# A change to a kernel

A Trainium2 kernel in raw Bass. Each change is traced through the code before it is run; then its result is given, and at the end why.

## The inputs

From the reference program:

~~~python
D_MODEL = 1024
BATCH = 1
SEQ = 1024
DEPTH = 1
D_MIX = D_MODEL
SSM_WIDTH = D_MIX // 2
SSM_GROUP = 16
SSM_GROUPS = SSM_WIDTH // SSM_GROUP
SSM_STATE = 64
MLA_HEADS = 4
QK_NOPE = 128
QK_ROPE = 64
QK_DIM = QK_NOPE + QK_ROPE
V_HEAD = 128
MLA_WIDTH = MLA_HEADS * V_HEAD
Q_LORA = 256
KV_LORA = 128
PLE_DIM = 256
ROPE_THETA = 10000.0
Q_BLOCK = 128
LN_EPS = 1e-5
RMS_EPS = 1e-6
DT_MIN = 1e-3
DT_MAX = 1e-1
MAX_POS_OFFSET = 4096
DEEPNORM_ALPHA = (2 * DEPTH) ** 0.25
DEEPNORM_BETA = (8 * DEPTH) ** -0.25
IN_SPLITS = (SSM_WIDTH, SSM_WIDTH, Q_LORA, KV_LORA, QK_ROPE, MLA_WIDTH)
D_IN = sum(IN_SPLITS)
IN_SPLIT_POINTS = tuple(int(v) for v in np.cumsum(IN_SPLITS)[:-1])
GRID_W = 64
HEAD_DIM = 64
N_HEADS_DIL = 8
N_HEADS_NA = 8
WIDTH_DIL = N_HEADS_DIL * HEAD_DIM
WIDTH_NA = N_HEADS_NA * HEAD_DIM
DIL_PATTERNS = ((128, 1), (512, 4), (2048, 16))
QUERY_BLOCK = 64
NA_ROWS_MAX = 8
NA_COLS = 16
T5_BUCKETS = 32
T5_MAX_DISTANCE = 1024
D_FF = 2816
CONV_WIDTH = 3
def setup_inputs(seed=0):
    out = dict(first_inputs(seed))
    for name, value in second_inputs(seed + 1).items():
        if name != "x":
            out[name + "_2"] = value
    return out
def setup_inputs(seed=0):
    import zlib
    import numpy as np
    out = dict(_drawn_inputs(seed))
    spreads = {}
    factors = {'a_re': 64.0,
     'a_im': 64.0,
     'log_dt': 64.0,
     'b_re': 64.0,
     'b_im': 64.0,
     'c_re': 64.0,
     'c_im': 64.0,
     'b_glu': 8.0,
     'q_norm_g': 8.0,
     'kv_norm_g': 8.0,
     'g_mix_2': 8.0,
     'g_ffn_2': 3.758,
     'conv_b_2': 8.0,
     'g_final_2': 2.704}
    for name, (base, spread) in spreads.items():
        noise = np.random.default_rng([zlib.crc32(name.encode()), seed]).standard_normal(out[name].shape)
        drawn = base * np.exp(spread * noise) if base else spread * noise
        out[name] = __import__('jax').numpy.asarray(drawn.astype(out[name].dtype))
    for name, factor in factors.items():
        out[name] = (out[name] * factor).astype(out[name].dtype)
    return out
~~~

## The kernel

This version passes the check below. Parts that the changes do not touch are left out, as marked.

~~~python
import math
from contextlib import ExitStack
import numpy as np
import concourse.bass as bass
from concourse import mybir
F32 = mybir.dt.float32
I32 = mybir.dt.int32
F32R = mybir.dt.float32r
ALU = mybir.AluOpType
ACT = mybir.ActivationFunctionType
P = 128
SEQ = 1024
# ... lines 13 to 15 left out
PAGE = 1024
RING = 4
# ... lines 18 to 21 left out
GROUPS, GC, STATE = 32, 16, 64
PAIRS = GROUPS // 2
STEP = P // GC
CHUNKS = SEQ // STEP
# ... lines 26 to 29 left out
_TWO_PI = 2 * math.pi
TP1 = float(np.float32(round(_TWO_PI * 2 ** 9) / 2 ** 9))
TP2 = float(np.float32(round((_TWO_PI - TP1) * 2 ** 22) / 2 ** 22))
TP3 = float(np.float32(_TWO_PI - TP1 - TP2))
# ... lines 34 to 43 left out
ONE_COUNT = {"kv_tile": ("z_tile", 16), "q_tile": ("z_tile", 28), "qr_tile": ("z_tile", 32), "glu_tile": ("z_tile", 34),
             "wo_tile": ("z_tile", 38), "pg_tile": ("z_tile", 46),
             "kv_free": ("z_free", 16), "q_free": ("z_free", 28), "yg_ready": ("z_free", 32), "glu_sig": ("z_free", 36), "pp_out0": ("p_weight_landed", 16),
             "c_low": ("x_low", 8), "k_low": ("x_low", 11), "q_low": ("x_low", 15),
             "gm_high": ("win_high", 16), "x_whole": ("win_high", 20), "u_high": ("win_high", 28)}
def program(nc, t, out):
    with ExitStack() as ctx:
        sems = {}
        def S(name):
            name = ONE_COUNT.get(name, (name, 0))[0]
            if name not in sems:
                sems[name] = ctx.enter_context(nc.semaphore(name))
            return sems[name]
        def T(name, n):
            return S(name), ONE_COUNT[name][1] + n if name in ONE_COUNT else n
# ... lines 59 to 71 left out
        def page(a, n=1, off=0):
            return cols(a * PAGE + off, (a + n) * PAGE + off)
        def pages(a, n):
            return page(a, n).rearrange("p (k t) -> p k t", k=n)
        def two(b):
            return ps[:, b:b + 2, :].rearrange("p a b -> p (a b)")
# ... lines 78 to 80 left out
        rope_c = sb("rope_c", 2)
# ... lines 82 to 94 left out
            return vec[:, a + k:a + k + 1]
        def VV(name):
            a, n = VEC[name]
            return vec[:, a:a + n]
        ring = pages(0, RING)
# ... lines 100 to 106 stand in the diff
        CKV = page(22)
        KR = page(23)
        GM = pages(24, 4)
        UU = page(28, 4).rearrange("p (g n) -> p g n", g=GROUPS)
        TMPA = page(28, 2)
# ... lines 112 to 114 left out
        GSB = TM[0:GC]
# ... lines 116 to 122 left out
        KNH, KNL = rounded_pages("k_high", 36, 4), rounded_pages("k_low", 8, 4)
        QRS = rounded_pages("q_rot_parts", 32, 4)
        KRH, KRL = rounded_pages("k_rot_high", 44, 1)[0], rounded_pages("k_rot_low", 46, 1)[0]
        VT = pages(40, 4).rearrange("p k (a d) -> p (k a) d", a=2)
        CM = page(45)
        COS, SIN = page(48), page(49)
        OBUF = [page(12 + i).rearrange("p (k d) -> p k d", k=8) for i in range(2)]
        PP = pages(28, FT)
        PT_FIRST, W_PP, PP_FIRST, X_SUM = pages(20, 2), pages(22, 2), (pages(12, 4), pages(40, 4)), page(27)
        X2, X2_SUM = pages(42, FT), page(15)
# ... lines 133 to 138 left out
        y_dram = nc.dram_tensor("ssm_out_by_step", (P, GROUPS, CHUNKS), F32, kind="Internal").ap()
        K2 = pages(20, 4)
        V2 = page(24, 4).rearrange("p (k d) -> p k d", k=8)
        OAT = pages(28, 4)
        DQ, DK, DVT = pages(28, 4), pages(24, 4), pages(38, 4)
# ... lines 144 to 147 left out
        QN2, ONT = pages(12, 4), pages(16, 4)
# ... lines 149 to 154 left out
        VTR = pages(16, 4)
        MRG, GT = pages(20, FT), pages(38, 2)
        U2_G, P1_G, U3_G, S2_G = (cols(40 * PAGE + BANK * k, 40 * PAGE + BANK * (k + 1)) for k in range(4))
        ACTV, UPB, UPC = pages(20, 6), pages(38, 2), pages(18, 2)
# ... lines 159 to 164 left out
        HV, HV2, H4 = pages(24, FT), pages(20, FT), pages(16, 4)
        X3, X4 = pages(12, FT), pages(4, FT)
# ... lines 167 to 178 left out
        RING_LOW = rounded_pages("w_in_low", 0, RING)
        IN_LOW = [RING_LOW[b % RING] for b in IN_BLOCK]
# ... lines 181 to 243 left out
        ACT_STEP = {"w_pp_high0": 1, "w_pp_high1": 2, "c_ready": 3, "dt_ready": 4, "mag_ready": 5, "sin_ready": 7,
# ... lines 245 to 305 left out
        def attention_dve(dve, A, bufs, items, per_turn, turns, scale, before):
            SBUF, PTB = bufs
            n, step, used = len(items), 0, 0
            for what in steps_of(items, per_turn, turns):
                if what is not None:
                    pair = two(2 * (used % 2))
# ... lines 312 to 335 left out
                if 0 <= j < n:
# ... lines 337 to 343 left out
                    dve.tensor_copy(PTB[j % 2][:, 0:h], two(4)[:, 0:h]).then_inc(S(f"{A}_pt_dve"), 1)
# ... lines 345 to 351 left out
        def attention_act(act, A, bufs, items, scale):
            SBUF, PTB = bufs
            n = len(items)
            for i in range(n + LAG):
# ... lines 356 to 364 left out
                if 0 <= j < n:
                    w = items[j][2]
                    if w > P:
# ... lines 368 to 371 left out
                        act.activation(PTB[j % 2][:, BANK:BANK + h], two(4)[:, BANK:BANK + h], ACT.Copy)\
                            .then_inc(S(f"{A}_pt_act"), 1)
        def scores_used(items, per_turn, turns, i):
            return [w for w in steps_of(items, per_turn, turns) if w is not None].index(i) + 1
        NSB = 3
        BUFS_1 = ([page(20), page(22), page(21)], [page(47), page(23)])
        BUFS_2 = ([page(32), page(33), page(34)], [page(35), page(36)])
# ... lines 379 to 385 stand in the diff
                    wide = 256 if qb == 0 else 768 if qb == 4 else w
                    for c0 in range(0, wide, BANK):
                        c1 = min(wide, c0 + BANK)
                        sc.append((c0, c1, QNH[h][:, q], KNH[h][:, c0:c1], True, False))
                        sc.append((c0, c1, QNH[h][:, q], KNL[h][:, c0:c1], False, False))
                        sc.append((c0, c1, QNL[h][:, q], KNH[h][:, c0:c1], False, False))
                        sc.append((c0, c1, QRS[h][:, q], KRH[:, c0:c1], False, False))
                        sc.append((c0, c1, QRS[h][:, q], KRL[:, c0:c1], False, True))
                    items.append((sc, CM[:, SEQ - w:SEQ], w,
                                  lambda k, h=h: VT[:, k, h * P:(h + 1) * P], P,
                                  OBUF[h % 2][:, qb, :]))
# ... lines 397 to 662 left out
        def norm_pe(pe, N, kts, src, ones_, centered, T, ready=None, parts=FT):
# ... lines 664 to 670 left out
            for k in range(kts):
                pe.wait_ge(S("norm_square"), tiles_to(N, k + 1))
                sum_tiles(pe, 2, ones_, T[k % 2], k == 0, k == kts - 1).then_inc(S("norm_square_used"), 1)
# ... lines 674 to 761 left out
        def squares_act(act, N, kts, src, epscol, centered, T):
# ... lines 763 to 768 left out
            act.wait_ge(S("norm_square_used"), tiles_to(N, kts))
# ... lines 770 to 784 left out
        def rstd_dve(dve, N, kts, src, centered, T, between=None):
# ... lines 786 to 822 left out
        def latent_spread_pe(pe, N):
# ... lines 824 to 826 left out
            else:
                pe.wait_ge(S("ssm_ps_read"), 24)
# ... lines 829 to 845 left out
        def latent_low_dve(dve, i):
            x, _, gain = latent(i)
            dve.wait_ge(S("norm_ready"), tiles_to("kv_norm", i + 1))
            dve.scalar_tensor_tensor(C_LOW[i], x, gain, C_HIGH[i].bitcast(F32), ALU.mult, ALU.subtract)\
                .then_inc(S("c_low"), 1)
# ... lines 851 to 879 left out
        def embed_pe(pe):
            def first_ready(n, s):
                if s == 0 and n != 1:
                    pe.wait_ge(S("dve_step"), DVE_STEP["p_high0" if n == 0 else "p_low0"])
                if s in (0, 2) and n == 0:
                    pe.wait_ge(S("act_step"), ACT_STEP["w_pp_high0"] + s // 2)
# ... lines 886 to 888 left out
            pe.wait_ge(S("dve_step"), DVE_STEP["p_low1"])
# ... lines 890 to 900 left out
            pe.wait_ge(S("act_step"), ACT_STEP["w_pp_high2"])
# ... lines 902 to 914 left out
        def in_high(act, i):
            act.wait_ge(S(f"w_landed{IN_BLOCK[i] % RING}"), 16 * (IN_BLOCK[i] // RING + 1))
            if 4 <= i < 8:
                act.wait_ge(S("z_tile"), i - 3)
# ... lines 919 to 922 left out
            elif i == 11:
                act.wait_ge(S("z_tile"), 10)
            elif i in (12, 13):
                act.wait_ge(S("ssm_ps"), 16)
            elif i >= 14:
                act.wait_ge(S("z_tile"), i - 1)
            act.activation(IN_HIGH[i], ring[:, IN_BLOCK[i] % RING, :], ACT.Copy).then_inc(S("win_high"), 1)
        def embed_act(act):
# ... lines 931 to 942 left out
            act.activation(pp_piece(W_PP_HIGH, 2), pp_piece(W_PP, 2), ACT.Copy).then_inc(S("act_step"), 1)
# ... lines 944 to 998 left out
        K_BANK = (5, 0, 2, 5)
        TEMPS_3 = (page(12), page(13), page(14))
        BLOCKS_WIN = 32
        B_UKV, B_UQ, B_GLU = 32, 33, 35
# ... lines 1003 to 1120 left out
        def down_slot(d):
            return (B_DOWN + d) % RING
# ... lines 1123 to 1128 left out
        def down_landed(d):
            slot = down_slot(d)
            return S(f"w_landed{slot}"), 16 * (len(range(slot, B_DOWN, RING)) +
# ... lines 1132 to 1147 left out
        def _(sp):
            def load(b, q, src, cols=PAGE):
                sp.dma_start(ring[:, b % RING, 0:cols], src).then_inc(S(f"w_landed{b % RING}"), 16)
            def tile_of(w, m):
                return (w[bass.ds(m, 1)].rearrange("a p n -> (a p) n"), w.shape[2])
# ... lines 1153 to 1164 left out
            for i in range(IN_FIRST):
                load(i, None, *tile_of(t["w_in"], IN_ORDER[i]))
# ... lines 1167 to 1169 left out
            def former_used(b):
                if b - RING in ADA_BLOCKS:
                    sp.wait_ge(S("ada_used"), ADA_BLOCKS.index(b - RING) + 1)
                else:
                    sp.wait_ge(S("win_low_used"), IN_BLOCK.index(b - RING) + 1)
            for b in [4, 5, 6, 7] + [x for j in range(8, 28, 2) for x in (j + 1, j)] + list(range(28, B_UKV)):
                former_used(b)
                if b in ADA_BLOCKS:
# ... lines 1178 to 1186 stand in the diff
                o = b - RING
                if o < B_WOUT:
                    return "w_used", o + 1
                if KINDS[o - B_WOUT] == "summed":
                    X = UP if o >= B_UP else OUT if o >= B_WOUT2 else GATES
# ... lines 1192 to 1194 left out
            def stage(b0, per, its, srcs):
                for j, (src, cols) in enumerate(srcs(0)):
                    name, count = slot_free(b0 + j)
                    sp.wait_ge(S(name), count)
                    load(b0 + j, None, src, cols)
                if its > 1:
                    kinds = KINDS[b0 - B_WOUT:b0 - B_WOUT + per]
                    more = {"w_split": kinds.count("split"), "raw_used": kinds.count("raw")}
                    with sp.Fori(1, its) as i:
                        for j, (src, cols) in enumerate(srcs(i)):
                            name, count = slot_free(b0 + per + j)
                            sp.wait_ge(S(name), i * more[name] + (count - more[name]))
                            load(b0 + j, None, src, cols)
            def ada_blocks(w, ada0):
                return lambda i: [x for j in range(4) for x in (tile_of(w, i * 4 + j),
                                                                tile_of(t["w_ada"], i * 4 + (ada0 + j)))]
            stage(B_WOUT, 8, 2, ada_blocks(t["w_out"], 16))
            for x in PG_ORDER:
                stage(B_WPG + x, 1, 1, lambda i: [tile_of(t["w_ada"], 24 + x // 2) if x % 2 else tile_of(t["w_pg"], x // 2)])
            stage(B_V1, 4, 1, lambda i: [tile_of(t["w_v_dil"], b) for b in range(4)])
# ... lines 1215 to 1225 left out
            stage(B_V2, 4, 1, lambda i: [tile_of(t["w_v_na"], b) for b in range(4)])
# ... lines 1227 to 1253 left out
            for n in range(N_GATES):
                stage(B_MERGE + 2 * n, 2, 1, lambda i: [tile_of(t["w_gates"], 2 * n + j) for j in range(2)])
# ... lines 1256 to 1258 left out
            def branch_block(m):
                stage(B_BRANCH + m, 1, 1, lambda i: [tile_of(t["w_branch"], m)])
# ... lines 1261 to 1286 left out
            for d in range(4 * DOWN_PAIRS):
# ... lines 1288 to 1294 left out
                else:
                    sp.wait_ge(*down_freed(d - RING))
# ... lines 1297 to 1315 left out
        def _(pool):
            def ada_sum(a):
                b = ADA_BLOCKS[a]
                x = ring[:, b % RING, :]
                pool.wait_ge(S(f"w_landed{b % RING}"), 16 * (b // RING + 1))
# ... lines 1321 to 1328 left out
            def in_low(i):
                pool.wait_ge(S("win_high"), i + 1)
                pool.tensor_tensor(IN_LOW[i], ring[:, IN_BLOCK[i] % RING, :], IN_HIGH[i].bitcast(F32), ALU.subtract)\
                    .then_inc(S("win_split"), 1)
            for i in range(3):
                pool.wait_ge(S("act_step"), ACT_STEP[f"w_pp_high{i}"])
# ... lines 1335 to 1340 left out
            pool.wait_ge(S("act_step"), ACT_STEP["c_ready"])
# ... lines 1342 to 1345 left out
            def gather(s):
                pool.dma_start(UU[s * GC:(s + 1) * GC, :, :],
                               x_dram.rearrange("(g c) t -> c g t", c=GC)[:, :, s * CHUNKS:(s + 1) * CHUNKS])\
                    .then_inc(S("u_landed"), 16)
            for i in range(6, N_IN):
# ... lines 1351 to 1353 left out
                if i == 9:
                    pool.wait_ge(S("z_tile"), 8)
                    pool.memset(TM, 0.0).then_inc(S("pool_step"), 1)
                in_low(i)
                if i == 6:
                    pool.wait_ge(S("x_in_dram"), 16)
                    pool.wait_ge(S("dve_step"), DVE_STEP["w_table"])
# ... lines 1361 to 1364 left out
                if i == 14:
                    pool.wait_ge(S("dve_step"), DVE_STEP["g_skip"])
                    for s in range(1, STEP):
                        pool.dma_start(TM[s * GC:(s + 1) * GC, :, s * GC:P], GSB[:, :, 0:P - s * GC])\
                            .then_inc(S("tm_landed"), 16)
            ada_sum(12)
            pool.wait_ge(S("dve_step"), DVE_STEP["states_ready"])
# ... lines 1372 to 1374 left out
            ada_sum(15)
            def u_low(i):
                raw = (B_UKV, B_UQ, B_UQ + 1)[i] % RING
                pool.wait_ge(S("act_step"), ACT_STEP["ukv_high"] + i)
                pool.tensor_tensor(RING_LOW[raw], ring[:, raw, :], U_HIGH[i].bitcast(F32), ALU.subtract)\
# ... lines 1380 to 1399 stand in the diff
            pool.wait_ge(*T("kv_tile", 12))
            pool.dma_start(GS, silu_dram[0:4].rearrange("k p t -> p k t")).then_inc(S("silu_back"), 16)
            pool.wait_ge(*T("qr_tile", 2))
            pool.dma_start(GM, silu_dram[4:8].rearrange("k p t -> p k t")).then_inc(S("silu_back"), 16)
            pool.memset(zero[:], 0.0).then_inc(S("pool_step"), 1)
# ... lines 1405 to 1413 left out
            def split(b, i=0, per=0):
                n, more = nth(b), KINDS[b - B_WOUT:b - B_WOUT + per].count("split")
                pool.wait_ge(S(f"w_landed{b % RING}"), i * (16 * per // RING) + 16 * (b // RING + 1))
# ... lines 1417 to 1427 left out
                raw = ring[:, b % RING, :]
# ... lines 1429 to 1485 left out
            def gate_first(u):
                at, n = slice((u - 22) % 4 * 256, (u - 22) % 4 * 256 + 256), nth(B_MERGE)
                raw = ring[:, B_MERGE % RING, at]
                if u == 22:
                    pool.wait_ge(S("na_scores_read"), 32)
                    pool.wait_ge(S(f"w_landed{B_MERGE % RING}"), 16 * (B_MERGE // RING + 1))
# ... lines 1492 to 1500 left out
            def split_sums(X, free):
                split0 = parts_before(X)
                for s, (n, p) in enumerate(X.order):
# ... lines 1504 to 1508 left out
                    if p == 1:
                        second = X.base + 2 * n + 1
                        pool.wait_ge(S(f"w_landed{second % RING}"), 16 * (second // RING + 1))
# ... lines 1512 to 1535 left out
        def _(act):
# ... lines 1537 to 1539 left out
            act.activation(pp_piece(W_PP_HIGH, 0), pp_piece(W_PP, 0), ACT.Copy).then_inc(S("act_step"), 1)
            act.wait_ge(S("p_weight_landed"), 16)
            act.activation(pp_piece(W_PP_HIGH, 1), pp_piece(W_PP, 1), ACT.Copy).then_inc(S("act_step"), 1)
            act.wait_ge(S("vec_landed"), 32)
            act.activation(csilu[:], VV("c"), ACT.Silu).then_inc(S("act_step"), 1)
            act.activation(sm(3), sm(2), ACT.Exp).then_inc(S("act_step"), 1)
            act.wait_ge(S("dve_step"), DVE_STEP["dt_are"])
            act.activation(sm(6), sm(4), ACT.Exp).then_inc(S("act_step"), 1)
            act.wait_ge(S("dve_step"), DVE_STEP["theta_reduced"])
            act.activation(sm(7), sm(5), ACT.Sin).then_inc(S("act_step"), 1)
            act.activation(sm(8), sm(5), ACT.Sin, scale=0.5).then_inc(S("act_step"), 1)
# ... lines 1551 to 1555 left out
            act.dma_start(dsk[0:GC, :], t["dsk"]).then_inc(S("consts_landed"), 16)
            act.dma_start(rope_c[:], t["rope_c"]).then_inc(S("consts_landed"), 16)
            embed_act(act)
            in_high(act, 3)
            def z(tile, dst, func):
                act.wait_ge(S("z_tile"), tile + 1)
# ... lines 1562 to 1592 left out
            act.wait_ge(S("dve_step"), DVE_STEP["cp_table"])
            for x in range(8):
                act.wait_ge(S("ssm_ps"), x + 1)
                act.activation(PW[:, 2 * x:2 * x + 2, :, :].rearrange("p q i n -> p (q i n)"),
                               ps[:, 5 + x % 2, :], ACT.Copy).then_inc(S("ssm_ps_read"), 1)
# ... lines 1598 to 1600 left out
            for x in range(16, 24):
                q4, i = (x - 16) // 2, x % 2
                act.wait_ge(S("ssm_ps"), x - 7)
                act.activation(SS[:, i, 4 * q4:4 * q4 + 4, :].rearrange("p q n -> p (q n)"),
                               ps[:, 5 + x % 2, :], ACT.Copy).then_inc(S("ssm_ps_read"), 1)
# ... lines 1606 to 1609 left out
            for x in range(8, 16):
                r, odd = (x - 8) // 2, x % 2
                act.wait_ge(S("ssm_ps"), x + 9)
                act.activation(GSB[:, 8 * r + odd:8 * r + 8:2, :],
                               ps[0:GC, 5 + x % 2, :].rearrange("p (g n) -> p g n", g=4), ACT.Copy)\
                    .then_inc(S("ssm_ps_read"), 1)
# ... lines 1616 to 1623 left out
            act.wait_ge(S("dve_step"), DVE_STEP["g_skip"])
# ... lines 1625 to 1631 left out
            act.wait_ge(S("dve_step"), DVE_STEP["states_ready"])
# ... lines 1633 to 1637 left out
            def u_high(i):
                b = (B_UKV, B_UQ, B_UQ + 1)[i]
                act.wait_ge(S(f"w_landed{b % RING}"), 16 * (b // RING + 1))
                act.activation(U_HIGH[i], ring[:, b % RING, :], ACT.Copy).then_inc(S("act_step"), 1)
            for x in range(24, 32):
                r, odd = (x - 24) // 2, x % 2
                act.wait_ge(S("ssm_ps"), x + 1)
                act.activation(UU[:, 8 * r + odd:8 * r + 8:2, :],
                               ps[:, STATE_BANK[(x - 24) % 4], :].rearrange("p (g n) -> p g n", g=4), ACT.Copy)\
                    .then_inc(S("ssm_ps_read"), 1)
# ... lines 1648 to 1653 left out
                    latent_gain_act(act, 2)
                    u_high(2)
            for kt in range(8):
                act.wait_ge(*T("kv_tile", kt + 1))
                act.activation(VT[:, kt, :], ps[:, kt % 4, :], ACT.Copy).then_inc(S("kv_free"), 1)
# ... lines 1659 to 1676 stand in the diff
                    act.wait_ge(S("glu_used"), m - 1)
                act.activation(page(20 + m % 2), two(4 + 2 * (m % 2)), ACT.Sigmoid, bias=V("b_glu", m))\
                    .then_inc(S("glu_sig"), 1)
            act.activation(na_sum[:, 0:1], eps[:, 0:1], ACT.Exp)
            attention_act(act, "mla", BUFS_1, mla_items()[0], MLA_SCALE)
# ... lines 1682 to 1692 left out
            def pg_high(m):
                b = B_WPG + 2 * m
                act.wait_ge(S(f"w_landed{b % RING}"), 16 * (b // RING + 1))
                act.wait_ge(S("w_used"), B_WOUT + whole(b) - (2 if m < 5 else 1))
                act.wait_ge(S("w_high"), nth(b))
                act.activation(w_parts_1(b)[0], ring[:, b % RING, :], ACT.Copy).then_inc(S("w_high"), 1)
            for m in range(8):
                act.wait_ge(*T("pg_tile", m + 1))
                act.activation(X2[:, m, :], two(2 * (m % 2)), ACT.Sigmoid).then_inc(S("pg_free"), 1)
# ... lines 1702 to 1747 left out
            def qk_tiles(A, a0):
                for m in range(8):
                    act.wait_ge(S(f"{A}_qk_tile"), m + 1)
                    src = two(2 * (m % 2))
# ... lines 1752 to 1762 left out
            for j in range(2):
                act.wait_ge(S("dil_v_tiles"), j + 1)
                act.activation(DVT[:, j, :], two(2 * j), ACT.Copy).then_inc(S("dil_v_act"), 1)
# ... lines 1766 to 1774 left out
            def part_high(X, s):
# ... lines 1776 to 1784 left out
                if p in (1, 2, 4):
                    act.wait_ge(S(f"w_landed{b % RING}"), 16 * (b // RING + 1))
# ... lines 1787 to 1796 left out
            def gate_whole(i):
# ... lines 1798 to 1800 left out
                act.activation(GT[:, i % 2, :], two(2 * i), ACT.Sigmoid).then_inc(S("block_act"), 1)
# ... lines 1802 to 1925 left out
            def gelu(n):
                act.wait_ge(S("block_dve"), UP.dve["right_g", n])
                act.activation(UPB[:, 1, :], UPB[:, 1, :], ACT.Gelu_apprx_tanh).then_inc(S("block_act"), 1)
# ... lines 1929 to 1936 left out
            act.wait_ge(S(f"w_landed{(B_UP + 3) % RING}"), 16 * ((B_UP + 3) // RING + 1))
            act.wait_ge(S("tile_done"), UP_TILE + 2)
            act.wait_ge(S("w_high"), nth(B_UP + 3))
            act.activation(w_parts_up(3)[0], ring[:, (B_UP + 3) % RING, :], ACT.Copy).then_inc(S("w_high"), 1)
# ... lines 1941 to 1953 left out
            centre(1, 0, two(4))
            part_high(UP, 4)
            part_high(UP, 5)
            for s in range(1, len(UP.order) + 1):
# ... lines 1958 to 1974 left out
                elif n == FIRST:
                    if p == 1:
                        t_high(4)
                        act.wait_ge(S("tile_done"), UP_TILE + 4)
                        centre(1, 1, two(6))
# ... lines 1980 to 1991 left out
            def bring_back(g):
                act.dma_start(pages(ACT_BACK[2 * g], 2), act_spill[2 * g:2 * g + 2].rearrange("k p t -> p k t"))\
# ... lines 1994 to 2022 left out
        def _(dve):
            chain = [0]
            def link(ins):
                chain[0] += 1
                ins.then_inc(S("dve_chain"), 1)
# ... lines 2028 to 2037 stand in the diff
                tt(ore, are, bre, ALU.mult)
                tt(t1, aim, bim, ALU.mult)
                tt(ore, ore, t1, ALU.subtract)
                tt(oim, are, bim, ALU.mult)
# ... lines 2042 to 2056 left out
            dve.sem_inc(S("ones_set"), 1)
            for i in range(2):
                dve.wait_ge(S("p_later_landed" if i else "p_landed"), 16 if i else 32)
                at = slice(i * BANK, (i + 1) * BANK)
                dve.tensor_copy(PT_HIGH[:, :, at], PT_FIRST[:, :, at]).then_inc(S("dve_step"), 1)
                dve.wait_ge(S("dve_step"), DVE_STEP["p_high1" if i else "p_high0"])
                dve.tensor_tensor(PT_LOW[:, :, at], PT_FIRST[:, :, at], PT_HIGH[:, :, at].bitcast(F32), ALU.subtract)\
                    .then_inc(S("dve_step"), 1)
            dve.wait_ge(S("vec_landed"), 32)
            dve.wait_ge(S("act_step"), ACT_STEP["dt_ready"])
            dve.tensor_tensor(sm(4), sm(3), sm(0), ALU.mult).then_inc(S("dve_step"), 1)
            tt(sm(5), sm(3), sm(1), ALU.mult)
            reduce_angle(sm(5), sm(9))
            dve.sem_inc(S("dve_step"), 1)
            embed_dve(dve, link)
            dve.wait_ge(S("act_step"), ACT_STEP["sin_ready"])
            dve.wait_ge(S("act_step"), ACT_STEP["mag_ready"])
# ... lines 2074 to 2113 left out
            def steps_by_channels(x, n):
                return x.unsqueeze(3).to_broadcast((P, PAIRS, n, GC))
# ... lines 2116 to 2131 left out
            kre, kim = (sm(x).unsqueeze(2).to_broadcast((P, PAIRS, GC)) for x in (11, 12))
            cmul(KB[:, 0], KB[:, 1], BC[:, 0], BC[:, 1], kre, kim, smalls(6, 16))
            dve.sem_inc(S("dve_step"), 1)
# ... lines 2135 to 2137 left out
            tc = cols(32 * PAGE, 32 * PAGE + PAIRS * 144).rearrange("p (q s c) -> p q s c", q=PAIRS, c=GC)
# ... lines 2139 to 2146 left out
            dve.sem_inc(S("dve_step"), 1)
# ... lines 2148 to 2162 left out
            dve.sem_inc(S("dve_step"), 1)
            def skip():
                dve.wait_ge(S("ssm_ps_read"), 24)
                dve.wait_ge(S("consts_landed"), 64)
                dg = cols(_bc, _bc + GROUPS * GC, GC).rearrange("p (g c) -> p g c", g=GROUPS)
                tt(dg, ident[0:GC, 0:GC].unsqueeze(1).to_broadcast((GC, GROUPS, GC)),
                   dsk[0:GC, :].unsqueeze(2).to_broadcast((GC, GROUPS, GC)), ALU.mult)
                tt(GSB[:, :, 0:GC], GSB[:, :, 0:GC], dg, ALU.add)
                dve.sem_inc(S("dve_step"), 1)
            T1, T2 = (page(a).rearrange("p (q n) -> p q n", q=PAIRS // 2) for a in (32, 33))
            dve.wait_ge(S("ssm_ps_read"), 16)
# ... lines 2174 to 2199 left out
                tt(s1[:, :, 1:], T2[:, :, n1], T1[:, :, n1], ALU.add)
            link(dve.memset(S0[:, :, 0:1], 0.0))
            link(dve.memset(S1[:, :, 0:1], 0.0))
            dve.sem_inc(S("dve_step"), 1)
            latent_rstd_dve(dve, "kv_norm")
# ... lines 2205 to 2231 stand in the diff
                    dve.wait_ge(S("ssm_ps"), 32)
                    tt(page(46), page(46), COS, ALU.mult)
                    tt(page(47), page(47), SIN, ALU.mult)
                    tt(page(46), page(46), page(47), ALU.add)
# ... lines 2236 to 2238 left out
                dve.tensor_tensor(QNL[m], two(2 * (m % 2)), QNH[m].bitcast(F32), ALU.subtract).then_inc(S("q_low"), 1)
            for m in range(2):
                dve.wait_ge(*T("qr_tile", m + 1))
                tt(page(47), two(4 - 4 * m), COS, ALU.mult)
                tt(page(22), two(6 - 4 * m), SIN, ALU.mult)
                dve.sem_inc(S("qr_free"), 1)
                tt(page(47), page(47), page(22), ALU.add)
                for i in range(2):
                    own, other = slice(64 * i, 64 * i + 64), slice(64 - 64 * i, 128 - 64 * i)
                    link(dve.tensor_copy(QRS[2 * m + i][own, :], page(47)[own, :]))
                    tt(QRS[2 * m + i][other, :], page(47)[own, :], QRS[2 * m + i][own, :].bitcast(F32), ALU.subtract)
# ... lines 2250 to 2256 stand in the diff
                                       page(20 + m % 2).rearrange("p (s n) -> p s n", s=STEP), ALU.mult))
                dve.sem_inc(S("glu_used"), 1)
            dve.wait_ge(S("silu_back"), 32)
            for m in range(3):
# ... lines 2261 to 2274 left out
            for m in range(8):
                dve.wait_ge(*T("wo_tile", m + 1))
                dve.scalar_tensor_tensor(XN[:, m, :], XN[:, m, :], ALPHA, two(2 * (m % 2)),
# ... lines 2278 to 2300 left out
            def modulation_1():
# ... lines 2302 to 2304 left out
                dve.sem_inc(S("gains_made"), 1)
# ... lines 2306 to 2318 left out
            def mean_square():
# ... lines 2320 to 2323 left out
                dve.sem_inc(S("mean_square"), 1)
# ... lines 2325 to 2356 left out
            for j in range(2, 4):
                dve.wait_ge(S("dil_v_tiles"), j + 1)
                dve.tensor_copy(DVT[:, j, :], two(2 * j)).then_inc(S("dil_v_dve"), 1)
# ... lines 2360 to 2374 left out
            dve.sem_inc(S("gains_made"), 1)
# ... lines 2376 to 2384 left out
            def c_sum(X, n, p, out_, t, part, given):
                dve.wait_ge(S("tile_done"), X.done(n, p))
                dve.wait_ge(S("block_act"), X.act[given, n])
                dve.tensor_tensor(out_[:, t * BANK:(t + 1) * BANK], ps[:, up_bank(n) + (1 if p == 2 else 2), :],
                                  part, ALU.add).then_inc(S("block_dve"), 1)
# ... lines 2390 to 2441 left out
            def out_sum(n, p, what, tile, t):
# ... lines 2443 to 2450 left out
                if what in ("c21", "c12"):
                    dve.wait_ge(S("block_dve"), OUT.dve[what, n])
                    dve.sem_inc(S("x3_ready"), 1)
            def merged(m):
# ... lines 2455 to 2458 left out
                dve.tensor_tensor(a, a, two(bank), ALU.mult).then_inc(S("branch_read"), 1)
                dve.tensor_tensor(b, b, two(bank + 2), ALU.mult).then_inc(S("branch_read"), 1)
# ... lines 2461 to 2704 left out
        def _(pe):
            def block_landed(b, q=None):
                pe.wait_ge(S(f"w_landed{b % RING}"), 16 * (b // RING + 1) if q is None else q * 16 + 16)
            def tile(bank, slot, rhs, kts=FT, at=0, start=True, stop=True, k0=0, step=P, give_back=False, ready=None,
                     between=None):
                for k in range(kts):
                    if ready:
                        ready(k)
                    if between and k == kts // 2:
                        between()
                    for nt in range(2):
                        mm = pe.matmul(ps[:, bank + nt, :], ring[:, slot, at + k * step:at + k * step + P],
                                       rhs(k0 + k)[:, nt * BANK:(nt + 1) * BANK],
                                       start=start and k == 0, stop=stop and k == kts - 1)
                        if give_back and k == 0 and nt == 0:
                            mm.then_inc(S("w_used"), 1)
                return mm
# ... lines 2722 to 2752 left out
            def tile3(bank, slot, give_back=None, waits=None, between=None, step=None):
# ... lines 2754 to 2767 left out
            def in_first():
# ... lines 2769 to 2784 left out
                for i in range(IN_FIRST):
                    in_products(2 * i, (IN_HIGH[i],), XL, stop=True,
                                ready=None if i else lambda k: pe.wait_ge(S("x_low"), k + 1)).then_inc(S("z_tile"), 1)
            def in_tile(i):
# ... lines 2789 to 2795 left out
                in_products(bank, (IN_HIGH[i],), XL, stop=True).then_inc(S("z_tile"), 1)
            pe.wait_ge(S("ones_set"), 1)
            embed_pe(pe)
            pe.wait_ge(S("act_step"), ACT_STEP["c_ready"])
# ... lines 2800 to 2802 left out
            pe.wait_ge(S("dve_step"), DVE_STEP["w_table"])
            pe.wait_ge(S("consts_landed"), 64)
            for x in range(8):
                if x >= 2:
                    pe.wait_ge(S("ssm_ps_read"), x - 1)
# ... lines 2808 to 2812 left out
            pe.wait_ge(S("u_landed"), 16 * STEP)
            for x in range(16, 24):
                pe.wait_ge(S("ssm_ps_read"), x - 9)
# ... lines 2816 to 2824 left out
            pe.wait_ge(S("dve_step"), DVE_STEP["cp_table"])
            for x in range(8, 16):
                pe.wait_ge(S("ssm_ps_read"), x + 7)
# ... lines 2828 to 2840 left out
            pe.sem_inc(S("w_used"), B_UKV)
            pe.wait_ge(S("dve_step"), DVE_STEP["states_ready"])
            pe.wait_ge(S("tm_landed"), 16 * (STEP - 1))
            for r in range(4):
                if r < 2:
                    pe.wait_ge(S("z_free"), 15 + r)
                else:
                    pe.wait_ge(S("ssm_ps_read"), 22 + 2 * r)
# ... lines 2849 to 2855 left out
                for j in range(4):
                    for i in range(2):
                        for odd in range(2):
                            h, q = slice(64 * odd, 64 * odd + 64), 4 * r + j
                            mm = pe.matmul(state(j, odd), CP[h, i, q, GC:GC + P], SS[h, i, q, :], start=False,
# ... lines 2861 to 2876 left out
            u_weights = [(U_HIGH[i], RING_LOW[b % RING]) for i, b in enumerate((B_UKV, B_UQ, B_UQ + 1))]
# ... lines 2878 to 2886 left out
            for kt in range(8):
                if kt in (0, 2):
                    pe.wait_ge(S("ssm_ps_read"), 30 + kt)
                if kt >= 4:
                    pe.wait_ge(*T("kv_free", kt - 3))
# ... lines 2892 to 2895 left out
            for m in range(4):
                if m == 0:
                    pe.wait_ge(S("norm_scaled"), tiles_to("q_norm", 2))
                elif m < 3:
                    pe.wait_ge(*T("kv_free", 4 + 2 * m))
                else:
                    pe.wait_ge(*T("kv_free", 9))
                    pe.wait_ge(*T("k_low", 1))
                latent_tile(K_BANK[m], 0, (0,), m * P).then_inc(S("kv_tile"), 1)
            pe.wait_ge(*T("kv_tile", 12))
            pe.sem_inc(S("w_used"), 1)
            pe.wait_ge(*T("c_low", 3))
            pe.wait_ge(S("pool_step"), POOL_STEP["uq_low0"])
            for m in range(4):
                if m < 2:
                    pe.wait_ge(*T("kv_free", 10 + m))
                    pe.wait_ge(*T("k_low", 2 + m))
# ... lines 2913 to 2917 left out
            pe.sem_inc(S("w_used"), 1)
            pe.wait_ge(S("pool_step"), POOL_STEP["uq_low1"])
            for m in range(2):
                if m == 0:
                    pe.wait_ge(S("ada_read"), 1)
                    pe.wait_ge(*T("kv_free", 12))
                    pe.wait_ge(*T("k_low", 4))
# ... lines 2925 to 2930 left out
            pe.wait_ge(*T("qr_tile", 2))
            pe.sem_inc(S("w_used"), 1)
            pe.wait_ge(*T("yg_ready", 4))
            pe.wait_ge(S("qr_free"), 1)
            for m in range(4):
# ... lines 2936 to 2942 stand in the diff
                    pe.wait_ge(*T("glu_tile", m + 1))
                    pe.sem_inc(S("w_used"), 1)
            pe.wait_ge(S("dve_step"), DVE_STEP["rotary_ready"])
            attention_pe(pe, "mla", BUFS_1, *mla_items(), lambda i: pe.wait_ge(*T("glu_sig", 4)) if i == LAG else None)
# ... lines 2947 to 3029 left out
            def qk_tiles(A, base, a0):
                sets, banks = (8, 2) if A == "na" else (19, 3)
                for m in range(8):
# ... lines 3033 to 3038 left out
                    tile3(2 * (m % 2), n % 2, "w_used" if m else None,
                          between=(lambda: ada_column(a0 + m - 1, "raw_used")) if m else None)\
# ... lines 3041 to 3049 left out
            def values(A, base):
# ... lines 3051 to 3081 left out
                pe.sem_inc(S("w_used"), 1)
# ... lines 3083 to 3138 left out
            pe.sem_inc(S("w_used"), 1)
# ... lines 3140 to 3161 left out
            pe.sem_inc(S("w_used"), 1)
# ... lines 3163 to 3172 left out
            for s, (n, p) in enumerate(OUT.order):
# ... lines 3174 to 3182 left out
                for k in range(4):
                    if n == 0:
                        part = {1: ("b", k), 2: ("b", 4 + k), 3: ("b", 4 + k), 5: ("t1", k),
                                6: ("t2", 0), 7: ("t3", 0), 4: ("t4", 0)}[p]
                        pe.wait_ge(S("h_split"), OUT_PART[part])
# ... lines 3188 to 3302 left out
        "w_uq": tiled(_np.concatenate([uq_plain, uq_rot, halves(uq_rot)], axis=1), 512),
        "w_ukv": tiled(ukv, 1024), "w_pp": tiled(g["w_pp"][0], 512),
# ... lines 3305 to 3349 left out
~~~

## The check

Each version is built for the chip and then run in the instruction-level simulator with its race detector on. The run must end, and the outputs must be finite and agree with the reference within bounds. A version can fail by a data race, a semaphore race, a deadlock, NaN or inf, wrong values, a read of memory that it has not written, or a refusal by the build. The simulator fills memory that was never written with NaN and refuses most reads of bytes that still belong to an earlier tile.

## Change 1, to the kernel above

~~~diff
--- before.py
+++ after.py
@@ -100,7 +100,7 @@
         XN = pages(4, FT)
         XS = pages(12, 4)
         SS = page(12, 4).rearrange("p (i q n) -> p i q n", i=2, q=PAIRS)
-        YF = pages(12, 4)
+        YF = [page(a) for a in (12, 14, 13, 15)]
         GS = pages(16, 4)
         WB = page(20, 4).rearrange("p (i q n) -> p i q n", i=2, q=PAIRS)
         CQ = pages(20, 2)
@@ -379,7 +379,7 @@
         def mla_items():
             items = []
             for h in range(MLA_HEADS):
-                for qb in range(8):
+                for qb in (6, 7, 5, 3, 1, 0, 2, 4):
                     w = (qb + 1) * P
                     q = slice(qb * P, (qb + 1) * P)
                     sc = []
@@ -1178,9 +1178,32 @@
                     load(b, None, *tile_of(t["w_ada"], ADA_BLOCKS.index(b)))
                 else:
                     load(b, None, *tile_of(t["w_in"], IN_ORDER[IN_BLOCK.index(b)]))
-            for b, w, m in ((B_UKV, "w_ukv", 0), (B_UQ, "w_uq", 0), (B_UQ + 1, "w_uq", 1), (B_GLU, "w_glu", 0)):
-                former_used(b)
-                load(b, None, *tile_of(t[w], m))
+            def y_out(r):
+                sp.wait_ge(S("ssm_ps_read"), 26 + 2 * r)
+                if r:
+                    sp.wait_ge(S("y_in_dram"), 16 * r)
+                sp.dma_start(y_dram[:, 8 * r:8 * r + 8, :], UU[:, 8 * r:8 * r + 8, :]).then_inc(S("y_in_dram"), 16)
+            def y_back(k):
+                for g in range(8):
+                    sp.dma_start(YF[k][g * GC:(g + 1) * GC, :].rearrange("c (s n) -> c s n", s=STEP),
+                                 y_dram.rearrange("(s c) (k g) n -> k g c s n", c=GC, g=8)[k, g])\
+                        .then_inc(S("yf_landed"), 16)
+            former_used(B_UKV)
+            load(B_UKV, None, *tile_of(t["w_ukv"], 0))
+            y_out(0)
+            for m in range(2):
+                former_used(B_UQ + m)
+                load(B_UQ + m, None, *tile_of(t["w_uq"], m))
+            y_out(1)
+            y_back(0)
+            y_out(2)
+            y_back(1)
+            y_out(3)
+            y_back(2)
+            former_used(B_GLU)
+            load(B_GLU, None, *tile_of(t["w_glu"], 0))
+            sp.wait_ge(S("y_in_dram"), 4 * 16)
+            y_back(3)
             sp.wait_ge(S("w_used"), B_UKV + 1)
             load(B_GLU + 1, None, *tile_of(t["w_glu"], 1))
             def slot_free(b):
@@ -1380,20 +1403,13 @@
                     .then_inc(S("pool_step"), 1)
             u_low(0)
             u_low(1)
-            pool.wait_ge(S("ssm_ps_read"), 32)
-            pool.dma_start(y_dram, UU).then_inc(S("y_in_dram"), 16)
-            u_low(2)
-            pool.wait_ge(S("y_in_dram"), 16)
-            for g in range(8):
-                pool.dma_start(YF[g * GC:(g + 1) * GC, :, :].rearrange("c k (s n) -> c k s n", s=STEP),
-                               y_dram.rearrange("(s c) (k g) n -> g c k s n", c=GC, g=8)[g]).then_inc(S("yf_landed"), 16)
             pool.wait_ge(S("z_free"), N_IN)
             pool.wait_ge(S("dve_step"), DVE_STEP["cm_zero"])
             for half in range(2):
                 pool.dma_start(page(46)[64 * half:64 * half + 64, :], KR[0:64, :]).then_inc(S("kr_landed"), 16)
                 pool.dma_start(page(47)[64 * half:64 * half + 64, :], KR[64:128, :]).then_inc(S("kr_landed"), 16)
             pool.dma_start(CM[:, SEQ - P:SEQ], t["causal"]).then_inc(S("cm_landed"), 16)
-            pool.wait_ge(S("yf_landed"), 16 * 8)
+            pool.wait_ge(S("yf_landed"), 4 * 8 * 16)
             pool.wait_ge(S("gate_out0"), 64)
             pool.wait_ge(S("gate_out1"), 64)
             pool.wait_ge(S("z_tile"), N_IN)
@@ -1659,18 +1675,18 @@
             for m in range(4):
                 act.wait_ge(*T("kv_tile", 8 + m + 1))
                 act.activation(KNH[m], two(K_BANK[m]), ACT.Copy).then_inc(S("kv_free"), 1)
-                if m == 1:
+                if m == 3:
                     act.wait_ge(S("dve_step"), DVE_STEP["angle_reduced"])
                     act.activation(SIN, COS, ACT.Sin).then_inc(S("act_step"), 1)
                     act.activation(page(47), COS, ACT.Sin, scale=0.5).then_inc(S("act_step"), 1)
             ada_read(0, 16)
-            act.wait_ge(S("y_in_dram"), 16)
+            act.wait_ge(S("y_in_dram"), 4 * 16)
             for m in range(4):
                 act.wait_ge(*T("q_tile", m + 1))
                 act.activation(QNH[m], two(2 * (m % 2)), ACT.Copy).then_inc(S("q_free"), 1)
-            act.wait_ge(S("yf_landed"), 16 * 8)
+            act.wait_ge(S("yf_landed"), 4 * 8 * 16)
             for k in range(4):
-                act.activation(YF[:, k, :], YF[:, k, :], ACT.Gelu_apprx_tanh).then_inc(S("yg_ready"), 1)
+                act.activation(YF[k], YF[k], ACT.Gelu_apprx_tanh).then_inc(S("yg_ready"), 1)
             for m in range(4):
                 act.wait_ge(*T("glu_tile", m + 1))
                 if m >= 2:
@@ -2028,10 +2044,12 @@
                 dve.wait_ge(S("dve_chain"), chain[0])
             def tt(o, a, b, op):
                 link(dve.tensor_tensor(o, a, b, op))
-            def reduce_angle(a, n):
+            def reduce_angle(a, n, between=lambda: None):
                 link(dve.tensor_scalar(n, a, 1.0 / _TWO_PI, ROUND, ALU.mult, ALU.add))
                 link(dve.tensor_scalar(n, n, ROUND, None, ALU.subtract))
                 for part in (TP1, TP2, TP3):
+                    if part == TP2:
+                        between()
                     link(dve.scalar_tensor_tensor(a, n, -part, a, ALU.mult, ALU.add))
                 link(dve.tensor_scalar(a, a, PI_IN, -PI_IN, ALU.min, ALU.max))
             def cmul(ore, oim, are, aim, bre, bim, t1):
@@ -2205,27 +2223,30 @@
             latent_dve(dve, "kv_norm", (0,))
             latent_rstd_dve(dve, "q_norm")
             latent_dve(dve, "q_norm", (1, 2))
-            latent_low_dve(dve, 0)
+            for i in range(3):
+                latent_low_dve(dve, i)
+            def key_low(m):
+                dve.wait_ge(*T("kv_free", 8 + m + 1))
+                dve.tensor_tensor(KNL[m], two(K_BANK[m]), KNH[m].bitcast(F32), ALU.subtract).then_inc(S("k_low"), 1)
+            def first_keys_low():
+                dve.wait_ge(S("z_tile"), 16)
+                key_low(0)
+                key_low(1)
             pos_i = page(47).bitcast(I32)
             dve.wait_ge(S("pos_landed"), 16)
             link(dve.tensor_copy(COS, pos_i))
             dve.wait_ge(S("consts_landed"), 64)
             link(dve.tensor_scalar(COS, COS, rope_c[:, 0:1], None, ALU.mult))
-            reduce_angle(COS, SIN)
+            reduce_angle(COS, SIN, first_keys_low)
             dve.sem_inc(S("dve_step"), 1)
+            key_low(2)
+            key_low(3)
             link(dve.memset(CM, 0.0))
-            dve.wait_ge(S("z_tile"), 16)
-            latent_low_dve(dve, 1)
-            latent_low_dve(dve, 2)
-            for m in range(4):
-                dve.wait_ge(*T("kv_free", 8 + m + 1))
-                dve.tensor_tensor(KNL[m], two(K_BANK[m]), KNH[m].bitcast(F32), ALU.subtract).then_inc(S("k_low"), 1)
-                if m == 1:
-                    dve.wait_ge(S("act_step"), ACT_STEP["rope_sin"])
-                    link(dve.tensor_scalar(SIN, SIN, rope_c[:, 1:2], None, ALU.mult))
-                    tt(COS, page(47), page(47), ALU.mult)
-                    link(dve.tensor_scalar(COS, COS, -2.0, 1.0, ALU.mult, ALU.add))
-                    dve.sem_inc(S("dve_step"), 1)
+            dve.wait_ge(S("act_step"), ACT_STEP["rope_sin"])
+            link(dve.tensor_scalar(SIN, SIN, rope_c[:, 1:2], None, ALU.mult))
+            tt(COS, page(47), page(47), ALU.mult)
+            link(dve.tensor_scalar(COS, COS, -2.0, 1.0, ALU.mult, ALU.add))
+            dve.sem_inc(S("dve_step"), 1)
             for m in range(4):
                 if m == 2:
                     dve.wait_ge(S("kr_landed"), 64)
@@ -2250,7 +2271,7 @@
             dve.sem_inc(S("dve_step"), 1)
             def gated(m):
                 dve.wait_ge(*T("glu_sig", m + 1))
-                tt(page(20 + m % 2), page(20 + m % 2), YF[:, m, :], ALU.mult)
+                tt(page(20 + m % 2), page(20 + m % 2), YF[m], ALU.mult)
             def gated_state(m):
                 link(dve.tensor_tensor(GS[:, m, :].rearrange("p (n s) -> p s n", s=STEP),
                                        GS[:, m, :].rearrange("p (n s) -> p s n", s=STEP),
@@ -2936,7 +2957,7 @@
                 block_landed(B_GLU + m // 2)
                 if m >= 2:
                     pe.wait_ge(*T("glu_sig", m - 1))
-                mm = tile(4 + 2 * (m % 2), (B_GLU + m // 2) % RING, lambda k: YF[:, k, :], kts=4,
+                mm = tile(4 + 2 * (m % 2), (B_GLU + m // 2) % RING, lambda k: YF[k], kts=4,
                           at=(m % 2) * P, step=2 * P)
                 mm.then_inc(S("glu_tile"), 1)
                 if m % 2:
~~~

### Trace

1. The hunks, in the diff's order.
- YF becomes a list of pages 12, 14, 13, 15, where it was `pages(12, 4)`.
- `mla_items` walks qb as 6, 7, 5, 3, 1, 0, 2, 4.
- SP gains `y_out(r)` and `y_back(k)` (semaphores `ssm_ps_read`, `y_in_dram`, `yf_landed`), interleaved with the loads of B_UKV=32, B_UQ=33/34 and B_GLU=35 (ring slots 0, 1, 2, 3).
- Pool loses seven lines: the wait for `ssm_ps_read` 32, the `y_dram` DMA, `u_low(2)`, the wait for `y_in_dram`, and the gather loop with its two-line DMA. Its `yf_landed` wait becomes 512.
- ACT moves the sine activations from m == 1 to m == 3, waits for `y_in_dram` 64 and `yf_landed` 512, and indexes `YF[k]`.
- `reduce_angle` gains `between`.
- DVE moves `latent_low_dve` 1 and 2, `key_low`, the CM memset and the rope steps.
- `gated` and the PE glu tile index `YF[m]` and `YF[k]`.

2. YF against SS. SS is `page(12, 4)` viewed as (i q n), with i of 2, q of 16 and n of 128. Part i=0 is pages 12 and 13, and i=1 is pages 14 and 15. Round r reads q = 4r..4r+3, so rounds 0 and 1 read pages 12 and 14, and rounds 2 and 3 read pages 13 and 15. `y_back(0)` (page 12) follows the wait for `ssm_ps_read` 28 in `y_out(1)`. The count is 24 before x=24, and x=27 makes it 28, which needs `ssm_ps` 28, so rounds 0 and 1 are finished. `y_back(1)` (page 14) follows 30. `y_back(2)` (page 13) and `y_back(3)` (page 15) follow 32. The permuted pages close the question for SS.

3. Does each gather read DRAM that has landed? `y_out(r)` waits for `y_in_dram` 16*r before issuing. Thus `y_out(1)` establishes 16 before `y_back(0)`, `y_out(2)` establishes 32 before `y_back(1)`, and `y_out(3)` establishes 48 before `y_back(2)`. `sp.wait_ge(S("y_in_dram"), 4 * 16)` precedes `y_back(3)`. Group block k is exactly the block that `y_out(k)` wrote. Only one store is in flight on the semaphore at a time, so the Trainium skill's DMA warning about shared semaphores does not bite. `yf_landed` is awaited only at the full total, 4*8*16 = 512, which no partial landing can reach.

4. Does `y_out` read complete UU? Round r is written by x = 24+2r and 25+2r, giving count 26+2r, the value awaited. ACT then writes disjoint groups. This closes.

5. Do the SP loads now wait on something that needs them? The UQ loads wait behind `ssm_ps_read` 26. ACT's `u_high` calls sit among the x = 24..31 trips, but the lines that place them are left out. This stays open and decides nothing here.

6. DVE and ACT order around the keys. PE's m=3 key tile waits for `T("kv_free", 9)` and `T("k_low", 1)`. ACT supplies `kv_free` 9 at m=0 with no wait on the angle, and DVE's `first_keys_low` supplies `k_low` 1. `key_low(1)` needs `kv_free` 10, from ACT m=1, also independent of the angle. `key_low(2)` and `key_low(3)` need 11 and 12, which ACT increments before or at the m=3 activation. ACT's wait for `angle_reduced` comes after that activation, and DVE raises it before `key_low(2)`. There is no cycle. `if part == TP2` fires `between` once, assuming the three parts differ, which they do by construction.

7. `latent_low_dve(1)` and `latent_low_dve(2)` now run before `dve.wait_ge(S("z_tile"), 16)`. Could C_LOW[1] or C_LOW[2] overlay something the last input tiles still read? The placement of C_LOW is left out, so this is possible only.

8. Rope values. ACT writes SIN and page 47 after `angle_reduced`, and DVE waits for `rope_sin` before reading them. Pool's write to page 47 waits for `cm_zero`; the first `dve_step` increment after the CM memset is the one after the COS formula, so page 47 has been consumed by then. This closes.

9. The removed Pool block. Its lines were a wait, a DMA, `u_low(2)`, a wait and the gather. SP takes over the transfers. Who now performs `u_low(2)`? The new Pool text is `u_low(0)`, `u_low(1)`, then `pool.wait_ge(S("z_free"), N_IN)`. The header's count of 20 lines becoming 13 agrees with a net loss of seven, so nothing is hidden inside the hunk. No added line anywhere calls `u_low` or writes `RING_LOW[2]` from U_HIGH[2]. For i=2, raw = 34 % 4 = 2, and its increment on `pool_step` was the one named `uq_low1`.

10. Who needs it? PE, after the q tiles, executes `pe.wait_ge(S("pool_step"), POOL_STEP["uq_low1"])` before its `for m in range(2)` loop of rotary tiles. The POOL_STEP table is left out and unchanged. For the passing version the wait had to cover the third `u_low`, since the rotary tiles use the low part of block 34 (`u_weights` pairs U_HIGH[i] with RING_LOW). Its number is therefore at least the count after `u_low(2)`. Now `pool_step` stops one short after `u_low(1)`.

11. Can a later increment fill the gap? Pool's next steps are `z_free`, `cm_zero`, the KR and causal DMAs on other semaphores, the waits for `yf_landed`, `gate_out0`, `gate_out1` and `z_tile`, then `kv_tile` 12, the GS DMA, and `pool.wait_ge(*T("qr_tile", 2))`. The next printed `pool_step` increment is `pool.memset(zero[:], 0.0)`, after that wait. `T("qr_tile", 2)` is `z_tile` 34, and q tiles end at 28+4 = 32. Counts 33 and 34 come from the rotary tiles, which stand behind PE's wait for `uq_low1`. PE waits for Pool's memset and Pool waits for PE's rotary tiles.

12. Does any other engine break the cycle? `z_tile` 33 and 34 are raised by PE alone in the printed order. DVE blocks on `T("qr_tile", 1)`, ACT on `T("glu_tile", 1)` after its gelu, and SP on `w_used`. None of them raises `pool_step`. The cycle holds on every schedule.

13. Item order. Each item carries its own q, w, mask and OBUF slice, and `wide` still depends on qb. Lines that may rely on head-internal order are left out, and they come after the blocked point.

14. Weighing. The missing `u_low(2)` is certain and leaves PE and Pool waiting on each other. The C_LOW move could be a race, but only through unseen placement, and the UQ load order could at worst be another hang. The forecast is a hang, with PE stopped at `uq_low1` and Pool at `qr_tile` 2.

Verdict before the run: it deadlocks (chance of passing: 3 in 100).

### Result

The version deadlocked.

~~~text
DeadlockException: Deadlock detected!
simulate(): machine quiescent with 9 timeline(s) still parked — deadlock:
  Core 0: PE waits for PL, PL waits for PE.
  The program has branches, so an instruction said to be still to come may never run.
  Core 0: PE is stuck at I-10542 (EventSemaphore, just before kernel.py:2904): pool_step (Sem141) is 6 and must be >= 7. PL I-1259 (Memset, kernel.py:1420) would add 1, but comes 1 instruction after I-1258, where PL is stuck; 6 more instructions would add to it.
  Core 0: PL is stuck at I-1258 (DMACopy, kernel.py:1419): z_tile (Sem150) is 32 and must be >= 34. PE I-10567 (Matmult, kernel.py:2904) would add 1, but comes 25 instructions after I-10542, where PE is stuck; 21 more instructions would add to it.
  Core 0: DVE is stuck at I-6195 (TensorTensor, kernel.py:2046): z_tile (Sem150) is 32 and must be >= 33. PE I-10567 (Matmult, kernel.py:2904) would add 1, but comes 25 instructions after I-10542, where PE is stuck; 21 more instructions would add to it.
  Core 0: ACT is stuck at I-2968 (Activation, kernel.py:1694): z_tile (Sem150) is 32 and must be >= 35. PE I-10567 (Matmult, kernel.py:2904) would add 1, but comes 25 instructions after I-10542, where PE is stuck; 21 more instructions would add to it.
  Core 0: SP is stuck at I-350 (DMACopy, kernel.py:1150): w_used (Sem119) is 34 and must be >= 35. PE
~~~

## Trying a fix

Steps 9 to 11 found it. `pool_step` at 6 of 7 is PE's wait for `uq_low1`; `z_tile` at 32 of 34 is Pool's wait for `T("qr_tile", 2)`. A repair must restore the deleted `u_low(2)` before that Pool wait, beside its siblings.

~~~diff
--- before.py
+++ after.py
@@ -1404,4 +1404,5 @@
             u_low(0)
             u_low(1)
+            u_low(2)
             pool.wait_ge(S("z_free"), N_IN)
             pool.wait_ge(S("dve_step"), DVE_STEP["cm_zero"])
~~~

The call waits for ACT's third `u_high`, which ACT has passed in the stalled run, then writes the low part of block 34 and raises `pool_step` to 7. PE can run the rotary tiles, and Pool's later counts regain their old values. The remaining risk lies behind the stall: the new `mla_items` order meets left-out attention lines for the first time, and a wait there could depend on it. That weighs less than the certain cure. Chance of passing: 86 in 100.

The patched version passed the check.

The run confirms that the restored call ends the wait between PE and Pool, and that the rest of the change passes with it, though no run tested its other hunks alone. The patched version was not run on a chip. The patch cures the fault, adds no wait between engines that the kernel before the change lacked, and takes back only one deleted line. The call need not stand beside its siblings: the line just after Pool's `z_free` wait could have held it too (not run).

## Why change 1 failed

The rule, an increment that a consumer's wait needs never comes if it sits behind a wait for what that consumer does later, follows from the code and is confirmed by the runs. Before the change, `u_low(2)` stood in Pool's queue ahead of the wait for the rotary tiles, so PE's wait was always fed first.

The restored call supplies data, not just a count: it also writes the low part of the third weight block. A chip would hang as well (not run), since the Trainium skill's page on debugging hangs names unsatisfiable semaphore waits as a cause.

The trace in hindsight. The forecast was right, by the real cause. Steps 9, 10 and 11 decided the case.

The message bears out step 12: DVE, ACT and SP were parked behind the same two engines. Step 5's doubt about the SP loads and step 7's about `C_LOW` rested on left-out lines. The patched version keeps both orders, so neither fails the check. It also keeps the item order of step 13. Step 10 inferred the awaited number without the `POOL_STEP` table; the message gives it as 7.

To carry over. When lines move to another engine's queue, list every deleted line, find where each now runs, and recount any semaphore that it incremented up to each wait on that semaphore.
